# Tail of the MoE layer: order of the final-gain broadcast, the residual kept in PSUM, the last expert pair and the closing norm

A Trainium2 kernel in Tile, reviewed for correctness before it was run.

## The reference

~~~python
import numpy as np
import jax
import jax.numpy as jnp
from jax import lax
D_MODEL = 1024
BATCH = 1
SEQ = 512
DEPTH = 1
MIX = D_MODEL // 2
GM_CHUNK = 128
GM_GROUPS = 4
GM_GW = MIX // GM_GROUPS
CONV_WIDTH = 4
LRU_BLOCKS = 8
LRU_BW = MIX // LRU_BLOCKS
LRU_C = 8.0
N_HEADS = 8
HEAD_DIM = MIX // N_HEADS
N_KV = 2
HPG = N_HEADS // N_KV
CMP_LEN = 32
CMP_STRIDE = 16
SLC_LEN = 64
SLC_TOPN = 8
WIN = 512
Q_BLOCK = 128
NSA_Q = N_HEADS * HEAD_DIM
NSA_KV = N_KV * HEAD_DIM
POOL_WINDOWS = (2, 4, 8, 16)
POOL_GROUPS = len(POOL_WINDOWS)
POOL_GW = MIX // POOL_GROUPS
N_BRANCH = 4
N_GROUPS = 4
EXPERTS_PER_GROUP = 4
N_EXPERTS = N_GROUPS * EXPERTS_PER_GROUP
EXPERT_TOPK = 2
D_EXPERT = D_MODEL // 2
EPS = 1e-6
NEG_INF = -1e30
FORCE_SCORE = 1e6
IN_SPLITS = (MIX, MIX, MIX, MIX, NSA_Q, 6 * NSA_KV, 3 * N_HEADS, MIX, N_BRANCH * D_MODEL)
N_IN = sum(IN_SPLITS)
kernel_name = 'hybrid_gated_mixers_hier_moe'
def rms_norm(x, g):
    xf = x.astype(jnp.float32)
    y = xf * lax.rsqrt(jnp.mean(xf * xf, axis=-1, keepdims=True) + EPS)
    return (y * g.astype(jnp.float32)).astype(x.dtype)
def gmlp_mixer(u, v, v_norm_g, ws, bs):
    B, S, _ = u.shape
    nc = S // GM_CHUNK
    u = jax.nn.gelu(u)
    v = rms_norm(jax.nn.gelu(v), v_norm_g).reshape(B, nc, GM_CHUNK, GM_GROUPS, GM_GW)
    causal = jnp.tril(jnp.ones((GM_CHUNK, GM_CHUNK), dtype=bool))
    w = jnp.where(causal[None], ws, 0.0)
    mixed = jnp.einsum('gts,bnsgc->bntgc', w, v) + bs.T[:, :, None]
    return u * mixed.reshape(B, S, MIX)
def rglru_mixer(gate_in, x_in, conv_w, conv_b, wa, ba, wx, bx, lam):
    B, S, C = x_in.shape
    f32 = jnp.float32
    xp = jnp.pad(x_in, ((0, 0), (CONV_WIDTH - 1, 0), (0, 0)))
    xc = conv_b + sum(xp[:, k:k + S] * conv_w[k] for k in range(CONV_WIDTH))
    xb = xc.reshape(B, S, LRU_BLOCKS, LRU_BW)
    r = jax.nn.sigmoid(jnp.einsum('bshi,hij->bshj', xb, wa).reshape(B, S, C) + ba)
    i = jax.nn.sigmoid(jnp.einsum('bshi,hij->bshj', xb, wx).reshape(B, S, C) + bx)
    log_a = -LRU_C * r.astype(f32) * jax.nn.softplus(-lam.astype(f32))
    a = jnp.exp(log_a)
    b = jnp.sqrt(-jnp.expm1(2.0 * log_a)) * (i * xc).astype(f32)
    def combine(c1, c2):
        a1, b1 = c1
        a2, b2 = c2
        return a1 * a2, a2 * b1 + b2
    _, h = lax.associative_scan(combine, (a, b), axis=1)
    return jax.nn.gelu(gate_in) * h.astype(x_in.dtype)
def _gather_blocks(blocks, idx):
    return blocks[idx].reshape(idx.shape[0], -1, blocks.shape[-1])
_gather_bg = jax.vmap(jax.vmap(_gather_blocks))
def nsa_mixer(q, kv, gate_logits, cmp_pe, cmp_w1, cmp_w2):
    B, S, _ = q.shape
    f32 = jnp.float32
    scale = HEAD_DIM ** -0.5
    t_pos = jnp.arange(S)
    qh = q.reshape(B, S, N_KV, HPG, HEAD_DIM).transpose(0, 2, 3, 1, 4)
    kv = kv.reshape(B, S, 6, N_KV, HEAD_DIM).transpose(2, 0, 3, 1, 4)
    n_sub = CMP_LEN // CMP_STRIDE
    n_chunk = S // CMP_STRIDE
    n_cmp = n_chunk - n_sub + 1
    chunks = kv[0:2].reshape(2, B, N_KV, n_chunk, CMP_STRIDE, HEAD_DIM)
    blocks = jnp.concatenate([chunks[:, :, :, j:j + n_cmp] for j in range(n_sub)], axis=4)
    blocks = blocks + cmp_pe[:, None, None, None]
    flat = blocks.reshape(2, B, N_KV, n_cmp, CMP_LEN * HEAD_DIM)
    hid = jax.nn.gelu(jnp.einsum('cbgnf,cgfe->cbgne', flat, cmp_w1))
    kvc = jnp.einsum('cbgne,cged->cbgnd', hid, cmp_w2)
    k_c, v_c = kvc[0], kvc[1]
    cmp_end = jnp.arange(n_cmp) * CMP_STRIDE + (CMP_LEN - 1)
    cmp_mask = cmp_end[None, :] <= t_pos[:, None]
    s_c = jnp.einsum('bgjsd,bgnd->bgjsn', qh, k_c).astype(f32) * scale
    p_c = jax.nn.softmax(jnp.where(cmp_mask, s_c, NEG_INF), axis=-1)
    p_c = jnp.where(jnp.any(cmp_mask, axis=-1)[:, None], p_c, 0.0)
    o_cmp = jnp.einsum('bgjsn,bgnd->bgjsd', p_c.astype(q.dtype), v_c)
    n_slc = S // SLC_LEN
    topn = min(SLC_TOPN, n_slc)
    c_start = np.arange(n_cmp) * CMP_STRIDE
    s_start = np.arange(n_slc) * SLC_LEN
    overlap = ((c_start[:, None] <= s_start[None, :] + SLC_LEN - 1)
               & (c_start[:, None] + CMP_LEN - 1 >= s_start[None, :])).astype(np.float32)
    imp = jnp.einsum('bgjsn,nm->bgsm', p_c, jnp.asarray(overlap))
    blk = jnp.arange(n_slc)
    cur = t_pos // SLC_LEN
    causal_blk = blk[None, :] * SLC_LEN <= t_pos[:, None]
    forced = (blk[None, :] == 0) | (blk[None, :] == cur[:, None]) | (blk[None, :] == cur[:, None] - 1)
    score = jnp.where(forced, FORCE_SCORE, jnp.where(causal_blk, imp, -1.0))
    top_val, top_idx = lax.top_k(score, topn)
    top_ok = top_val >= 0.0
    nq = S // Q_BLOCK
    ks_blk = kv[2].reshape(B, N_KV, n_slc, SLC_LEN, HEAD_DIM)
    vs_blk = kv[3].reshape(B, N_KV, n_slc, SLC_LEN, HEAD_DIM)
    def slc_block(args):
        q_b, idx_b, ok_b, t_b = args
        k_sel = _gather_bg(ks_blk, idx_b)
        v_sel = _gather_bg(vs_blk, idx_b)
        k_pos = idx_b[..., None] * SLC_LEN + jnp.arange(SLC_LEN)
        ok = (ok_b[..., None] & (k_pos <= t_b[:, None, None])).reshape(B, N_KV, Q_BLOCK, -1)
        s = jnp.einsum('bgjqd,bgqkd->bgjqk', q_b, k_sel).astype(f32) * scale
        p = jax.nn.softmax(jnp.where(ok[:, :, None], s, NEG_INF), axis=-1)
        return jnp.einsum('bgjqk,bgqkd->bgjqd', p.astype(q_b.dtype), v_sel)
    q_blocks = qh.reshape(B, N_KV, HPG, nq, Q_BLOCK, HEAD_DIM).transpose(3, 0, 1, 2, 4, 5)
    idx_blocks = top_idx.reshape(B, N_KV, nq, Q_BLOCK, topn).transpose(2, 0, 1, 3, 4)
    ok_blocks = top_ok.reshape(B, N_KV, nq, Q_BLOCK, topn).transpose(2, 0, 1, 3, 4)
    o_slc = lax.map(slc_block, (q_blocks, idx_blocks, ok_blocks, t_pos.reshape(nq, Q_BLOCK)))
    o_slc = o_slc.transpose(1, 2, 3, 0, 4, 5).reshape(B, N_KV, HPG, S, HEAD_DIM)
    n_pad = WIN // Q_BLOCK
    band_len = Q_BLOCK * (n_pad + 1)
    kw = jnp.pad(kv[4], ((0, 0), (0, 0), (WIN, 0), (0, 0))).reshape(B, N_KV, nq + n_pad, Q_BLOCK, HEAD_DIM)
    vw = jnp.pad(kv[5], ((0, 0), (0, 0), (WIN, 0), (0, 0))).reshape(B, N_KV, nq + n_pad, Q_BLOCK, HEAD_DIM)
    band_k = jnp.concatenate([kw[:, :, j:j + nq] for j in range(n_pad + 1)], axis=3)
    band_v = jnp.concatenate([vw[:, :, j:j + nq] for j in range(n_pad + 1)], axis=3)
    qb = qh.reshape(B, N_KV, HPG, nq, Q_BLOCK, HEAD_DIM)
    s_w = jnp.einsum('bgjiqd,bgikd->bgjiqk', qb, band_k).astype(f32) * scale
    q_idx = jnp.arange(Q_BLOCK)
    k_idx = jnp.arange(band_len)
    delta = WIN + q_idx[:, None] - k_idx[None, :]
    k_abs = (jnp.arange(nq)[:, None] - n_pad) * Q_BLOCK + k_idx[None, :]
    win_mask = ((delta >= 0) & (delta < WIN))[None] & (k_abs >= 0)[:, None, :]
    p_w = jax.nn.softmax(jnp.where(win_mask, s_w, NEG_INF), axis=-1)
    o_win = jnp.einsum('bgjiqk,bgikd->bgjiqd', p_w.astype(q.dtype), band_v).reshape(B, N_KV, HPG, S, HEAD_DIM)
    g = jax.nn.sigmoid(gate_logits.reshape(B, S, N_KV, HPG, 3).transpose(4, 0, 2, 3, 1))[..., None]
    o = g[0] * o_cmp + g[1] * o_slc + g[2] * o_win
    return o.transpose(0, 3, 1, 2, 4).reshape(B, S, NSA_Q)
def pool_mixer(xd, pool_w, pool_scale):
    B, S, C = xd.shape
    f32 = jnp.float32
    xf = xd.astype(f32)
    csum = jnp.pad(lax.cumsum(xf, axis=1), ((0, 0), (1, 0), (0, 0)))
    t = jnp.arange(S)
    outs = []
    for gi, w in enumerate(POOL_WINDOWS):
        c = csum[:, :, gi * POOL_GW:(gi + 1) * POOL_GW]
        lower = jnp.pad(c[:, :S + 1 - w], ((0, 0), (w - 1, 0), (0, 0)))
        cnt = jnp.minimum(t + 1, w).astype(f32)[None, :, None]
        outs.append((c[:, 1:] - lower) / cnt - xf[:, :, gi * POOL_GW:(gi + 1) * POOL_GW])
    pooled = jnp.stack(outs, axis=2).astype(xd.dtype)
    mixed = jnp.einsum('bsgi,gij->bsgj', pooled, pool_w).reshape(B, S, C)
    return mixed * pool_scale
def hybrid_mixer(h, w_in, gm_norm_g, gm_ws, gm_b, conv_w, conv_b, lru_wa, lru_ba, lru_wx,
                 lru_bx, lru_lambda, cmp_pe, cmp_w1, cmp_w2, pool_w, pool_scale, w_branch, w_out):
    B, S, _ = h.shape
    proj = h @ w_in
    cuts = np.cumsum(IN_SPLITS)[:-1].tolist()
    u, v, gate_b, rec_b, q, kv, nsa_g, xd, mg = jnp.split(proj, cuts, axis=-1)
    y_a = gmlp_mixer(u, v, gm_norm_g, gm_ws, gm_b)
    y_b = rglru_mixer(gate_b, rec_b, conv_w, conv_b, lru_wa, lru_ba, lru_wx, lru_bx, lru_lambda)
    y_c = nsa_mixer(q, kv, nsa_g, cmp_pe, cmp_w1, cmp_w2)
    y_d = pool_mixer(xd, pool_w, pool_scale)
    ys = jnp.stack([y_a, y_b, y_c, y_d])
    branch = jnp.einsum('nbsc,ncd->bsnd', ys, w_branch)
    gates = jax.nn.sigmoid(mg.reshape(B, S, N_BRANCH, D_MODEL))
    merged = jnp.sum(gates * branch, axis=2)
    return merged @ w_out
def hier_moe(h, wr_g, br_g, wr_e, br_e, w_gate, w_up, w_down):
    B, S, D = h.shape
    f32 = jnp.float32
    t = h.reshape(-1, D)
    T = t.shape[0]
    grp_p = jax.nn.softmax((t @ wr_g + br_g).astype(f32), axis=-1)
    grp_w, grp_idx = lax.top_k(grp_p, 1)
    exp_logits = (t @ wr_e + br_e).astype(f32).reshape(T, N_GROUPS, EXPERTS_PER_GROUP)
    in_grp = jnp.einsum('tge,tg->te', exp_logits, jax.nn.one_hot(grp_idx[:, 0], N_GROUPS, dtype=f32))
    top_l, top_e = lax.top_k(in_grp, EXPERT_TOPK)
    top_w = jax.nn.softmax(top_l, axis=-1) * grp_w
    expert_id = grp_idx * EXPERTS_PER_GROUP + top_e
    combine = jnp.sum(jax.nn.one_hot(expert_id, N_EXPERTS, dtype=f32) * top_w[..., None], axis=1)
    hid = jax.nn.silu(jnp.einsum('td,edf->etf', t, w_gate)) * jnp.einsum('td,edf->etf', t, w_up)
    hid = hid * combine.T[:, :, None].astype(hid.dtype)
    out = jnp.einsum('etf,efd->td', hid, w_down)
    return out.reshape(B, S, D)
def setup_inputs(seed: int = 0) -> dict:
    key = jax.random.key(seed)
    ks = iter(jax.random.split(key, 40))
    f32 = jnp.float32
    L = DEPTH
    def nrm(shape, scale):
        return jax.random.normal(next(ks), shape, f32) * scale
    def gain(shape):
        return 1.0 + 0.02 * jax.random.normal(next(ks), shape, f32)
    a_c = jax.random.uniform(next(ks), (L, MIX), f32, minval=0.9, maxval=0.999)
    a0 = a_c ** (1.0 / LRU_C)
    lru_lambda = jnp.log(a0) - jnp.log1p(-a0)
    return {
        'x': nrm((BATCH, SEQ, D_MODEL), 1.0),
        'norm1_g': gain((L, D_MODEL)),
        'w_in': nrm((L, D_MODEL, N_IN), D_MODEL ** -0.5),
        'gm_norm_g': gain((L, MIX)),
        'gm_ws': nrm((L, GM_GROUPS, GM_CHUNK, GM_CHUNK), GM_CHUNK ** -0.5),
        'gm_b': gain((L, GM_GROUPS, GM_CHUNK)),
        'conv_w': nrm((L, CONV_WIDTH, MIX), CONV_WIDTH ** -0.5),
        'conv_b': nrm((L, MIX), 0.02),
        'lru_wa': nrm((L, LRU_BLOCKS, LRU_BW, LRU_BW), LRU_BW ** -0.5),
        'lru_ba': nrm((L, MIX), 0.02),
        'lru_wx': nrm((L, LRU_BLOCKS, LRU_BW, LRU_BW), LRU_BW ** -0.5),
        'lru_bx': nrm((L, MIX), 0.02),
        'lru_lambda': lru_lambda,
        'cmp_pe': nrm((L, 2, CMP_LEN, HEAD_DIM), 0.02),
        'cmp_w1': nrm((L, 2, N_KV, CMP_LEN * HEAD_DIM, HEAD_DIM), (CMP_LEN * HEAD_DIM) ** -0.5),
        'cmp_w2': nrm((L, 2, N_KV, HEAD_DIM, HEAD_DIM), HEAD_DIM ** -0.5),
        'pool_w': nrm((L, POOL_GROUPS, POOL_GW, POOL_GW), POOL_GW ** -0.5),
        'pool_scale': gain((L, MIX)),
        'w_branch': nrm((L, N_BRANCH, MIX, D_MODEL), MIX ** -0.5),
        'w_out': nrm((L, D_MODEL, D_MODEL), D_MODEL ** -0.5),
        'norm2_g': gain((L, D_MODEL)),
        'router_w_group': nrm((L, D_MODEL, N_GROUPS), D_MODEL ** -0.5),
        'router_b_group': nrm((L, N_GROUPS), 0.01),
        'router_w_expert': nrm((L, D_MODEL, N_EXPERTS), D_MODEL ** -0.5),
        'router_b_expert': nrm((L, N_EXPERTS), 0.01),
        'moe_w_gate': nrm((L, N_EXPERTS, D_MODEL, D_EXPERT), D_MODEL ** -0.5),
        'moe_w_up': nrm((L, N_EXPERTS, D_MODEL, D_EXPERT), D_MODEL ** -0.5),
        'moe_w_down': nrm((L, N_EXPERTS, D_EXPERT, D_MODEL), D_EXPERT ** -0.5),
        'final_norm_g': gain((D_MODEL,)),
    }
def reference(x, norm1_g, w_in, gm_norm_g, gm_ws, gm_b, conv_w, conv_b, lru_wa, lru_ba, lru_wx,
              lru_bx, lru_lambda, cmp_pe, cmp_w1, cmp_w2, pool_w, pool_scale, w_branch, w_out,
              norm2_g, router_w_group, router_b_group, router_w_expert, router_b_expert,
              moe_w_gate, moe_w_up, moe_w_down, final_norm_g):
    h = x
    for l in range(DEPTH):
        h = h + hybrid_mixer(rms_norm(h, norm1_g[l]), w_in[l], gm_norm_g[l], gm_ws[l], gm_b[l],
                             conv_w[l], conv_b[l], lru_wa[l], lru_ba[l], lru_wx[l], lru_bx[l],
                             lru_lambda[l], cmp_pe[l], cmp_w1[l], cmp_w2[l], pool_w[l],
                             pool_scale[l], w_branch[l], w_out[l])
        h = h + hier_moe(rms_norm(h, norm2_g[l]), router_w_group[l], router_b_group[l],
                         router_w_expert[l], router_b_expert[l], moe_w_gate[l], moe_w_up[l],
                         moe_w_down[l])
    return rms_norm(h, final_norm_g)
_drawn_inputs = setup_inputs
def setup_inputs(seed=0):
    import zlib
    import numpy as np
    out = dict(_drawn_inputs(seed))
    spreads = {}
    factors = {'norm1_g': 2.81,
     'gm_norm_g': 38.616,
     'gm_b': 23.065,
     'lru_ba': 58.361,
     'lru_bx': 58.638,
     'cmp_pe': 64.0,
     'pool_scale': 19.788,
     'router_b_group': 29.832,
     'router_b_expert': 58.68,
     'final_norm_g': 7.483,
     'conv_b': 5.801,
     'norm2_g': 8.0,
     'router_w_group': 2.7,
     'router_w_expert': 3.0}
    for name, (base, spread) in spreads.items():
        noise = np.random.default_rng([zlib.crc32(name.encode()), seed]).standard_normal(out[name].shape)
        drawn = base * np.exp(spread * noise) if base else spread * noise
        out[name] = jnp.asarray(drawn.astype(out[name].dtype))
    for name, factor in factors.items():
        out[name] = (out[name] * factor).astype(out[name].dtype)
    return out
~~~

## The kernel before

This version deadlocked:

~~~text
DeadlockException: Deadlock detected!
Tile b_7477 (needed by I-7478, InstMatmult from kernel.py::1423) is waiting for a slot of tag 'b' (without tag= or offset=, a tile's tag is its name) of pool 'ps2' (bufs=6); all of that tag's slots are held by b_7433, b_7434, b_7439, b_7440, b_7445, b_7446.
If the tiles on a line above must be live at the same time, raise bufs= for their tag or give some of them another tag.
  line 1520, in kernel: with _tile.TileContext(nc) as tc:
~~~

Parts that the change does not touch are left out, as marked.

~~~python
from collections import deque
from contextlib import ExitStack
import concourse.bass as bass
import concourse.tile as tile
from concourse import mybir
from concourse.bass import ds
from concourse._compat import with_exitstack
FT = mybir.dt.float32
FR = mybir.dt.float32r
BF = mybir.dt.bfloat16
I32 = mybir.dt.int32
U32 = mybir.dt.uint32
AF = mybir.ActivationFunctionType
OP = mybir.AluOpType
AX = mybir.AxisListType
PSUM = bass.MemoryType.PSUM
DRAM = bass.MemoryType.DRAM
NEG = -1e30
EPS = 1e-6
EX = dict(uv=3500, lt=3000, xd=0, lru=2000, c1=0, c2=0, mix=0, rb=0, kc=0, v=2000)
FILL = 4400
ORDER = ("kc kc hid ws kvc v c v v v c q q u c u u u xd mix c xd pool mix "
         "mix xd mix pool xd pool rb rb lru rb lru rb lru gb gb pool gb lru gb")
WARM = (30, 6, 6, 2, 0)
# ... lines 25 to 69 left out
def hybrid_layer_kernel(ctx, tc, x, norm1_g, w_in, gm_norm_g, gm_ws, gm_b, conv_w, conv_b, lru_wa,
# ... lines 71 to 75 left out
    V, A, PE, G, S = nc.vector, nc.scalar, nc.tensor, nc.gpsimd, nc.sync
    dbg = dbg or {}
    T, D, KD, NT = 512, 1024, 8, 4
    NE, CAP, FE = 16, 128, 512
    NF, NL, HC = 3, 8, 64
    YS, NONE = NL * CAP, 4096
    C_U, C_V, C_GB, C_RB, C_Q, C_KV, C_XD, C_MG = 0, 512, 1024, 1536, 2048, 2560, 3352, 3864
    MM = 216
    def bcast(ap, n):
        return bass.AP(tensor=ap.tensor, offset=ap.offset, ap=[[0, 128], [1, n]])
    consts = ctx.enter_context(tc.tile_pool(name="consts", bufs=1, side="left"))
    dram = ctx.enter_context(tc.tile_pool(name="dram", bufs=1, space=DRAM))
    HN = dram.tile([T, D], FT, name="HN")
    YE = dram.tile([YS, D], FT, name="YE")
    def const(shape, dtype, name):
        return consts.tile(shape, dtype, name=name)
    raw = ctx.enter_context(tc.tile_pool(name="raw", bufs=3, side="left"))
    hl = ctx.enter_context(tc.tile_pool(name="hl", bufs=3, side="left"))
    small = ctx.enter_context(tc.tile_pool(name="small", bufs=4, side="left"))
    rsm = ctx.enter_context(tc.tile_pool(name="rsm", bufs=2, side="left"))
# ... lines 96 to 104 left out
    def pair(shape, pool=None):
# ... lines 106 to 109 left out
        for nm in ("hi", "lo"):
            t = (pool or hl).tile([128, 1024], FR, name=nm)[:, :n]
            r.append(t.rearrange("p (k f) -> p k f", k=shape[1]))
        return r
    def mmb():
        return ps.tile([128, T], FT, name="mm", bufs=3)
    def atb():
        return ps.tile([128, T], FT, name="at", bufs=4)
    nT = ctx.enter_context(tc.tile_pool(name="nT", bufs=1, side="left"))
    nh = nT.tile([128, KD, T], FR, name="nh")
    nl = nT.tile([128, KD, T], FR, name="nl")
    s_y = ExitStack()
    yp = s_y.enter_context(tc.tile_pool(name="yp", bufs=1, side="left"))
    y = {b: yp.tile([128, 4, T], FT, name=f"y{b}") for b in "dbca"}
    s_pc = ExitStack()
    pcp = s_pc.enter_context(tc.tile_pool(name="pcp", bufs=1, side="right"))
    def pconst(shape, dtype, name):
        return pcp.tile(shape, dtype, name=name)
    s_pre = ExitStack()
    pre = s_pre.enter_context(tc.tile_pool(name="pre", bufs=1, side="right"))
    xin = pre.tile([128, NT, D], FT, name="xin")
    xr = x[0].rearrange("(t p) d -> p t d", p=128)
    g1r = pre.tile([KD, 128], FT, name="g1r")
# ... lines 133 to 135 left out
    def load_cols(c0, n, parts=1):
        r = raw.tile([128, 2048], FT, name="raw")[:, :KD * n].rearrange("p (k f) -> p k f", k=KD)
# ... lines 138 to 168 left out
    def rstd(dst, ssq, n):
        m = small.tile([128, 4], FT, name="ms")
# ... lines 171 to 177 left out
    ps0 = s_ps0.enter_context(tc.tile_pool(name="ps0", bufs=1, space=PSUM))
    xt = [ps0.tile([128, T], FT, name=f"xt{k}") for k in range(KD)]
# ... lines 180 to 182 left out
    def norm_s(t):
        junk = pre.tile([128, D], FT, name="junk", bufs=2)
# ... lines 185 to 202 left out
    MZ = pconst([128, T], FT, "MZ")
# ... lines 204 to 249 left out
    def t2(name="t2", bufs=13):
        return wk.tile([128, T], FT, name=name, bufs=bufs)
# ... lines 252 to 305 left out
    Q = {}
# ... lines 307 to 323 left out
    wk = s_p1.enter_context(tc.tile_pool(name="wk", bufs=1, side="right", reuse_waits="tile"))
    psA = ExitStack()
    ps = psA.enter_context(tc.tile_pool(name="ps1", bufs=1, space=PSUM, reuse_waits="tile"))
    vs = wk.tile([128, NT, 256], FT, name="vs")
    ga = wk.tile([128, NT, 24], FT, name="ga")
    w2bd = wk.tile([128, 2, 128], FT, name="w2bd")
    kcbd = wk.tile([128, 2, 64], FT, name="kcbd")
    vcbd = wk.tile([128, 2, 2, 128], FT, name="vcbd")
    hid = wk.tile([128, 2, 32], FT, name="hid")
# ... lines 333 to 363 left out
    def k_split(g, p):
        KH = [wk.tile([128, T], FR, name=f"KH{a}") for a in range(2)]
        KL = [wk.tile([128, T], FR, name=f"KL{a}") for a in range(2)]
# ... lines 367 to 377 left out
    def q_split(pr):
        qs = []
        for h in range(2):
            r_, o_ = slice(h * 64, h * 64 + 64), slice(64 - h * 64, 128 - h * 64)
            q = wk.tile([128, T], FR, name="QS", bufs=2)
# ... lines 383 to 413 left out
    def cmp_jobs(g):
# ... lines 415 to 423 left out
        def post1(p):
            pc = t2().rearrange("p (i h n) -> p i h n", i=NT, h=4)
            mx = wk.tile([128, NT, 4], FT, name="cmx", bufs=2)
            sm = wk.tile([128, NT, 4], FT, name="csm", bufs=2)
# ... lines 428 to 459 left out
    def w1_prep():
        for c in range(2):
            w1.append(raw.tile([128, 2048], FT, name="raw").rearrange("p (g l e) -> p g l e", g=2, l=16))
# ... lines 463 to 467 left out
    vss = small.tile([128, 4], FT, name="vss", bufs=1)
    vrs = small.tile([128, 4], FT, name="vrs", bufs=1)
# ... lines 470 to 548 left out
    pw = wk.tile([128, 4, 128], FT, name="pw")
    S.dma_start(pw, pool_w[0].rearrange("g i j -> i g j"))
    wab = wk.tile([128, 2, 4, 128], FT, name="wab")
# ... lines 552 to 555 left out
    PO = {}
    def xd_post(gi):
        def f(p):
            w = 2 << gi
            X = t2()
# ... lines 561 to 569 left out
            f_ = small.tile([128, 16], FT, name="pf")
# ... lines 571 to 584 left out
    XC, TH, BB = {}, {}, {}
# ... lines 586 to 669 left out
    def att_s(n):
        g, u, i, a = units[n]
        N = 128 * (i + 1)
        KH, KL = KK[g]
# ... lines 674 to 680 left out
    def att_max(n):
        g, u, i, a = units[n]
        N = 128 * (i + 1)
        d = U[n]
        mx = small.tile([128, 2], FT, name="mx", bufs=4)
        d["sm"] = small.tile([128, 2], FT, name="sm", bufs=4)
# ... lines 687 to 695 left out
    def att_norm(n):
        g, u, i, a = units[n]
        N = 128 * (i + 1)
# ... lines 699 to 704 left out
    def att_t(n):
        g, u, i, a = units[n]
        N = 128 * (i + 1)
# ... lines 708 to 718 left out
    def att_v(n):
# ... lines 720 to 722 left out
        if (i, a) == (0, 0):
            accs[pr] = ps.tile([128, T], FT, name="acc", bufs=1)
# ... lines 725 to 735 left out
    NU = len(units)
# ... lines 737 to 762 left out
    ps = ctx.enter_context(tc.tile_pool(name="ps2", bufs=1, space=PSUM, reuse_waits="tile"))
    def bank(tag="b", bufs=6):
        return ps.tile([128, T], FT, name=tag, bufs=bufs)
    rt = ctx.enter_context(tc.tile_pool(name="rt", bufs=1, side="right", reuse_waits="tile"))
    hl2 = ctx.enter_context(tc.tile_pool(name="hl2", bufs=1, side="right", reuse_waits="tile"))
    wbx = ctx.enter_context(tc.tile_pool(name="wbx", bufs=1, side="right", reuse_waits="tile"))
    xmp = ctx.enter_context(tc.tile_pool(name="xmp", bufs=1, side="right", reuse_waits="tile"))
    xm = xmp.tile([128, NT * D], FT, name="xm")
    macc = xm.rearrange("p (k t) -> p k t", k=KD)
    x1 = xm.rearrange("p (t d) -> p t d", t=NT)
    mgp = ctx.enter_context(tc.tile_pool(name="mgp", bufs=1, side="right", reuse_waits="tile"))
    mhl = [mgp.tile([128, 2, KD, 128], FR, name=f"m{t}") for t in range(NT)]
    s_ac = ExitStack()
    acp = s_ac.enter_context(tc.tile_pool(name="acp", bufs=1, side="right", reuse_waits="tile"))
    s_wl = ExitStack()
    wo = []
    def wo_load(hf, q):
        r = raw.tile([128, 2048], FT, name="raw").rearrange("p (k f) -> p k f", k=4)
# ... lines 781 to 785 left out
    for bi, b in enumerate(order):
        br = "abcd".index(b)
        yh = acp.tile([128, 4, T], FR, name="yh", bufs=1)
        yl = acp.tile([128, 4, T], FR, name="yl", bufs=1)
# ... lines 790 to 793 left out
        if bi == 3:
            s_y.close()
            wlp = s_wl.enter_context(tc.tile_pool(name="wlp", bufs=1, side="left", reuse_waits="tile"))
            wo.append([wlp.tile([128, KD, 512], FR, name=n) for n in ("woh", "wol")])
            wo.append([nh, nl])
        for dblk in range(2):
            r_wb = (wbx.tile([128, 2048], FT, name="wbx") if bi + dblk else raw.tile([128, 2048], FT, name="raw"))
# ... lines 801 to 803 left out
            for d2 in range(2):
# ... lines 805 to 809 left out
                for d1 in range(2):
# ... lines 811 to 815 left out
                    tg = acp.tile([128, T], FT, name="tg", bufs=2)
# ... lines 817 to 826 left out
                    if not bi + dt_:
                        V.memset(acp.tile([128, 64], FT, name="gap"), 0.0)
# ... lines 829 to 836 left out
    wop = s_wo.enter_context(tc.tile_pool(name="wop", bufs=1, side="right", reuse_waits="tile"))
    for q in range(2):
        wo_load(1, q)
    wb = [[raw.tile([128, 2048], FT, name="raw")] for _ in range(3)] + [[wbx.tile([128, 2048], FT, name="wbx")]]
    def hl_pair(pool):
        return [pool.tile([128, 1024], FT, name=n) for n in ("hi", "lo")]
# ... lines 843 to 847 left out
    g2b = wop.tile([128, D], FT, name="g2b")
    G.dma_start(g2b, bcast(norm2_g[0], D))
    fgc = rt.tile([128, KD], FT, name="fgc")
    g2c = wop.tile([128, KD], FT, name="g2c")
    wr = wop.tile([128, KD, 24], FT, name="wr")
    br_ = wop.tile([128, 24], FT, name="br")
# ... lines 854 to 863 left out
    e16_i = wop.tile([128, 16], I32, name="e16_i")
    G.iota(e16_i, pattern=[[1, 16]], base=0, channel_multiplier=0)
    e16 = wop.tile([128, 16], FT, name="e16")
    V.tensor_copy(e16, e16_i)
    g16_i = wop.tile([128, 4, 4], I32, name="g16_i")
    G.iota(g16_i, pattern=[[1, 4], [0, 4]], base=0, channel_multiplier=0)
    g16 = wop.tile([128, 16], FT, name="g16")
    V.tensor_copy(g16, g16_i.rearrange("p a b -> p (a b)"))
    du_i = wop.tile([128, NT, 2], I32, name="du_i")
    G.iota(du_i, pattern=[[128, NT], [0, 2]], base=1, channel_multiplier=1)
    idx = rt.tile([128, NT, 2], I32, name="idx")
    ow = rt.tile([128, NT, 2, NE], FT, name="ow")
    pcs, ovs = [rt.tile([128, NT, 2], FT, name=n) for n in ("pcs", "ovs")]
    lz = rt.tile([128, 2, NT, 2], FT, name="lz")
    efs, rows = lz[:, 0], lz[:, 1]
    V.tensor_copy(rows, du_i)
    V.memset(rsm.tile([128, 32], FT, name="gap"), 0.0)
    cnt = rt.tile([128, 16], I32, name="cnt")
    cmax = rt.tile([128, 1], I32, name="cmax")
    ws = rt.tile([128, NE], FT, name="ws")
    Msel = [rt.tile([128, 16], BF, name=f"Msel{t}") for t in range(NT)]
    ss2 = wop.tile([128, NT, 2], FT, name="ss2")
    rs2 = rt.tile([128, NT], FT, name="rs2")
# ... lines 887 to 932 left out
    def wo_mm(t, hf):
# ... lines 934 to 939 left out
        jk = wop.tile([128, 512], FT, name="jk2", bufs=2)
        sumsq(ss2[:, t, hf:hf + 1], xs, jk)
    XS, MS = {}, {}
# ... lines 943 to 949 left out
    def sm(n, w):
        return rsm.tile([128, w], FT, name=n)
# ... lines 952 to 960 left out
    def r_top(t, p):
# ... lines 962 to 966 left out
        gi8 = rsm.tile([128, 8], U32, name="gi8")
# ... lines 968 to 975 left out
        ei8 = rsm.tile([128, 8], U32, name="ei8")
# ... lines 977 to 980 left out
        OH = rsm.tile([128, 2, 16], FT, name="OH")
# ... lines 982 to 994 left out
    def r_pos(t):
# ... lines 996 to 1000 left out
        sel = wop.tile([128, 128], FT, name="sel", bufs=4)
# ... lines 1002 to 1034 left out
    wbp = ctx.enter_context(tc.tile_pool(name="wbp", bufs=1, side="left", reuse_waits="tile"))
    wb += [[wbp.tile([128, 2048], FT, name=f"wb{i}")] for i in range(4)]
    load(len(wb))
    pend = []
    for t in range(NT):
# ... lines 1040 to 1045 left out
        wb.append([mgp.tile([128, 2048], FT, name=f"m{t}")])
# ... lines 1047 to 1072 left out
    ep = ctx.enter_context(tc.tile_pool(name="ep", bufs=2, side="right", reuse_waits="tile"))
    def x_tile(i, n, dt=FR):
        return ep.tile([128, KD, 128], dt, name=f"X{n}{i}", bufs=1)
    def h_tile(n, dt=FR):
        return ep.tile([128, 4, 128], dt, name=f"H{n}", bufs=1)
    XQ = [[x_tile(i, n) for n in "HL"] for i in range(2)]
    HQ = [h_tile(n) for n in "HL"]
    Ht = [ep.tile([128, FE], FT, name=f"H{i}", bufs=1) for i in range(2)]
# ... lines 1081 to 1088 left out
    def xsplit(q, p):
        XH, XL = q
# ... lines 1091 to 1107 left out
    def h_tr(H):
# ... lines 1109 to 1111 left out
        HH, HL = HQ
# ... lines 1113 to 1137 left out
    def places():
# ... lines 1139 to 1142 left out
        for k, d, n in ((key, cnt[:, NF:NL], NL - NF), (nk, cnt[:, NL:], NE - NL)):
            v8 = sm("g8", 8)
            i8 = rsm.tile([128, 8], U32, name="gi8")
# ... lines 1146 to 1156 left out
    def place_rows(p):
        key, nk, v1, v2 = KEYS
        wp, wd = sm("pen", 16), sm("e8", 8)
        fl = rsm.tile([128, 2, 16], FT, name="OH")
        it = CB["id"] = rsm.tile([128, 2, 16], I32, name="OH")
# ... lines 1162 to 1214 left out
        V.tensor_scalar(ef, rw, -1.0, float(NONE), op0=OP.mult, op1=OP.add)
        V.tensor_tensor(ef, ef, ov, op=OP.mult)
        V.tensor_tensor(rw, rw, ef, op=OP.add)
        V.tensor_copy(idx.rearrange("p t c -> p (t c)"), rw)
        V.tensor_scalar(rw, rw, -float(YS), None, op0=OP.add)
    def nextx(e):
        n = e + 1
        if n < NL:
            q[n] = xt(xl[n], XQ[n % 2])
        else:
            d = x_tile(0, "HL"[(n - NL) // 2 % 2], FT)
            for a in range(2):
                p = bank()
                for k in range(4):
                    c = (a * 4 + k) * 128
                    PE.transpose(p[:, k * 128:(k + 1) * 128], xl[n][:, c:c + 128], ident)
                o = d[:, a * 4:a * 4 + 4].rearrange("p k t -> p (k t)")
                (A.activation(o, p, AF.Copy) if a else V.tensor_copy(o, p))
            for h in range(2):
                q[n + 1 - h] = d[:, :, h * HC:h * HC + HC]
        m = n + XA - 1 if n < NL else n + 2 * (XA - 1)
        if m >= NL > n:
            m = NL + 2 * (m - NL)
        if m < NE:
            xl[m] = x_load(m)
    feed()
    q = {0: XQ[0]}
    after.append(xsplit(q[0], x0).ins)
    with tc.issue_after(after[0]):
        places()
        row_table()
    A.activation(small.tile([128, 1], FT, name="sil"), q[0][0][:, 4, :1].bitcast(FT), AF.Silu)
    XA = 3
    ph = Yt[1].rearrange("p (a s) -> p a s", s=CAP)
    for i in range(2 * NT):
        G.tensor_scalar(ph[:, i], slot, pcs[:, i // 2, i % 2:i % 2 + 1], None, op0=OP.is_equal)
    feed(4)
    after.clear()
    pgu, H, hq, Y, YQ = {}, {}, {}, {}, []
    def run_up(k, e, js):
        if js[0] == 0:
            pgu[k] = bank()
        for j in js:
            up_mm(pgu[k], q[e], take(), j)
        if js[-1] == 3 and k == "U":
            V.tensor_tensor(H[e], H[e], pgu[k], op=OP.mult)
        elif js[-1] == 3:
            H[e] = Ht[e % 2]
            A.activation(H[e], pgu[k], AF.Silu)
    def h_half(e, s):
        p = bank()
        for c in range(2):
            PE.transpose(p[:, c * 128:(c + 1) * 128], H[e][:, s * 256 + c * 128:s * 256 + c * 128 + 128], ident)
        o = [v[:, 2 * s:2 * s + 2].rearrange("p k t -> p (k t)") for v in HQ]
        split(o[0], o[1], p[:, :256])
    def up_halves(e):
        g, p, n = [], [bank(), bank()], [0, 0]
        for s, j in ((0, 0), (0, 1), (1, 0), (0, 2), (0, 3), (1, 1), (1, 2), (1, 3)):
            if j == len(g):
                feed(1)
                g.append(ready.popleft()[1])
            up_mm(p[s][:, :256], q[e], [v[:, :, s * 256:s * 256 + 256] for v in g[j]], j)
            n[s] += 1
            feed(min(2, 4 - len(g) + min(n)))
            if j == 3:
                c = slice(s * 256, s * 256 + 256)
                V.tensor_tensor(H[e][:, c], H[e][:, c], p[s][:, :256], op=OP.mult)
            if (s, j) == (1, 2):
                h_half(e, 0)
        hq[e] = HQ
    def run_dn(e, mid=None):
        po = [bank("x0", 2) for _ in range(2)]
        for j in range(4):
            dn_mm(po, hq[e], take(), j)
            if mid and not j:
                mid()
        Y[e] = Yt[e % 3]
        for hf in range(2):
            A.activation(Y[e][:, hf * 512:hf * 512 + 512], po[hf], AF.Copy, scale=(CB[0] if e else ws)[:, e:e + 1])
        G.dma_start(YE[e * CAP:e * CAP + CAP], Y[e])
    def s_up(k, e, js):
        if js[0] == 0:
            pgu[k] = bank()
        p = pgu[k]
        for j in js:
            i, w = raw_piece()
            for k2 in range(2):
                for h in range(2):
                    PE.matmul(p[h * HC:h * HC + HC, :256], q[e][:, 2 * j + k2],
                              w[:, k2 * 512 + h * 256:k2 * 512 + h * 256 + 256], start=j + k2 == 0,
                              stop=j == 3 and k2 == 1, skip_group_check=True)
            done(i)
        if js[-1] == 3 and k == "U":
            V.tensor_tensor(H[e], H[e], p[:, :256], op=OP.mult)
        elif js[-1] == 3:
            H[e] = Ht[e % 2][:, :256]
            A.activation(H[e], p[:, :256], AF.Silu)
    def s_tr(e):
        p = bank()
        for c in range(2):
            PE.transpose(p[:, c * 128:c * 128 + 128], H[e][:, c * 128:c * 128 + 128], ident)
        d = h_tile("HL"[e % 2], FT)[:, :2]
        A.activation(d.rearrange("p k t -> p (k t)"), p[:, :256], AF.Copy)
        hq[e] = [d[:, j % 2, j // 2 * HC:j // 2 * HC + HC] for j in range(4)]
    def pair_dn(i):
        po = [bank("x0", 2) for _ in range(2)]
        feed(8)
        r = [ready.popleft() for _ in range(8)]
        for j in range(4):
            v = [r[j // 2 * 4 + 2 * h + j % 2] for h in range(2)]
            for hf in range(2):
                for h in range(2):
                    PE.matmul(po[hf][h * HC:h * HC + HC], hq[NL + 2 * i + 1 - h][j],
                              v[h][1][:, hf * 512:hf * 512 + 512], start=j == 0, stop=j == 3, skip_group_check=True)
            for k, _ in v:
                done(k)
        YQ[:] = [x_tile(1, n).rearrange("p k f -> p (k f)") for n in "HL"]
        w = CB[1][:, i:i + 1]
        for hf in range(2):
            c = slice(hf * 512, hf * 512 + 512)
            A.activation(YQ[0][:, c], po[hf], AF.Copy, scale=w)
            V.scalar_tensor_tensor(YQ[1][:, c], po[hf], w, YQ[0][:, c].bitcast(FT), op0=OP.mult, op1=OP.subtract)
    XB, XP = [], {}
    def x1_split():
        XB.append(WT[0][:, 0, :128])
        A.activation(XB[0], ident, AF.Copy)
        XB.extend(v.rearrange("p (t a) f -> p t (a f)", t=NT) for v in (nh, nl))
        for t in range(NT):
            split(XB[1][:, t], XB[2][:, t], x1[:, t])
    def x1_mm(t):
        XP[t] = [bank() if t + 1 < NT else bank("x0", 2) for _ in range(2)]
        for hf, p in enumerate(XP[t]):
            for v in XB[1:]:
                PE.matmul(p, XB[0], v[:, t, hf * 512:hf * 512 + 512], start=v is XB[1], stop=False)
    PT, WT = [], []
    def pair_sel(i):
        if not i:
            PT.append(Yt[0].rearrange("p (a t s) -> p a t s", a=2, t=NT))
            WT.append(hl2.tile([128, 1024], FR, name="lo").rearrange("p (a t) -> p a t", a=2))
        d, w, r = PT[0][:, i % 2], WT[0][:, i % 2], sm("g8", 8).rearrange("p (t c) -> p t c", c=2)
        V.tensor_scalar(r, rows, -128.0 * (3 - i), None, op0=OP.add)
        for t in range(NT):
            V.tensor_scalar(d[:, t], slot, r[:, t, 0:1], None, op0=OP.is_equal)
            V.scalar_tensor_tensor(d[:, t], slot, r[:, t, 1:2], d[:, t], op0=OP.is_equal, op1=OP.add)
        p = bank()
        for t in range(NT):
            PE.transpose(p[:, t * 128:(t + 1) * 128], d[:, t], ident)
        A.activation(w, p, AF.Copy)
        return w
    def back(w, t):
        for hf in range(2):
            p = XP[t][hf] if t in XP else bank()
            c = slice(hf * 512, hf * 512 + 512)
            for j in range(2):
                PE.matmul(p, w[:, t * 128:(t + 1) * 128], YQ[j][:, c], start=t not in XP and j == 0, stop=j == 1)
            if t not in XP:
                V.tensor_tensor(x1[:, t, c], x1[:, t, c], p, op=OP.add)
    def gather():
        for c in range(2):
            for t in range(NT):
                G.indirect_dma_start(out=x1[:, t], out_offset=None, in_=YE, compute_op=OP.add,
                                     in_offset=bass.IndirectOffsetOnAxis(ap=idx[:, t, c:c + 1], axis=0),
                                     bounds_check=YS - 1, oob_is_err=False)
    for e in range(NE):
        up, i = run_up if e < NL else s_up, (e - NL) // 2
        up("G", e, range(4) if e < 2 else range(2))
        if e == 0:
            p = bank()
            for k in range(2 * NT):
                PE.matmul(p[:, :32], ph[:, k], tw[:, k], start=k == 0, stop=k == 2 * NT - 1)
            place_rows(p)
            up_halves(0)
            run_dn(0, lambda: h_half(0, 1))
            nextx(0)
            continue
        if e > 1:
            if e <= NL:
                hq[e - 1] = h_tr(H[e - 1])
            else:
                s_tr(e - 1)
            up("G", e, range(2, 4))
        if e < NL or (e - NL) % 2 and e + 1 < NE:
            nextx(e)
        if e == NL - 1:
            token_rows()
        if 1 < e <= NL:
            run_dn(e - 1)
        if e == NL:
            gather()
        if e > NL and (e - NL) % 2 == 0:
            pair_dn(i - 1)
        up("U", e, range(4))
        if e >= NL and (e - NL) % 2:
            wsel = pair_sel(i)
        elif e > NL:
            for t in range(NT):
                back(wsel, t)
        if e == NE - 2:
            x1_split()
    s_tr(NE - 1)
    for t in range(NT - 1):
        x1_mm(t)
    old = [w[0] for w in (wb[i % len(wb)] for i in range(len(order), len(order) + len(wb))) if len(w) == 1]
    fgb = old[0][:, :D]
    def final_g():
        for h in range(2):
            p = bank()
            for k in range(4):
                PE.matmul(p[:, k * 128:k * 128 + 128], fgc[:, 4 * h + k, None].to_broadcast([128, 128]), ident,
                          start=True, stop=True)
            A.activation(fgb[:, h * 512:h * 512 + 512], p, AF.Copy)
    pair_dn(3)
    FN = {}
    fin = [w[:, h * D:h * D + D] for w in old[1:4] for h in range(2)]
    def norm_s(t):
        s3 = small.tile([128, 2], FT, name="s3")
        for h in range(2):
            c = slice(h * 512, h * 512 + 512)
            A.activation(fin[4 + t % 2][:, c], XP[t][h] if XP else x1[:, t, c], AF.Square, scale=1.0 / 32, accum_out=s3[:, h:h + 1])
        FN[t] = s3
    def norm_r(t):
        s3, r3 = FN[t], small.tile([128, 1], FT, name="r3")
        V.tensor_scalar(r3, s3[:, 0:1], EPS, s3[:, 1:2], op0=OP.add, op1=OP.add)
        A.activation(r3, r3, AF.Sqrt)
        V.reciprocal(r3, r3)
        FN[t] = r3
    def put(t):
        o = fin[t]
        for h in range(2):
            c = slice(h * 512, h * 512 + 512)
            V.scalar_tensor_tensor(o[:, c], XP[t][h] if XP else x1[:, t, c], FN[t], fgb[:, c], op0=OP.mult, op1=OP.mult)
            S.dma_start(out[0, t * 128:(t + 1) * 128, c], o[:, c])
    s_man.enter_context(tc.manual_schedule(engines={V.engine}))
    final_g()
    sq = small.tile([128, 1], FT, name="sq")
    A.activation(sq, fgb[:, :1], AF.Square)
    A.activation(sq, sq, AF.Sqrt)
    for t in range(NT):
        if t + 1 == NT:
            x1_mm(t)
        back(wsel, t)
        norm_s(t)
        if t:
            norm_r(t - 1)
        if t > 1:
            put(t - 2)
    put(2)
    norm_r(3)
    put(3)
    s_man.close()
    many = nc.values_load(cmax[0:1, 0:1], min_val=0, max_val=16 * T)
    XP.clear()
    with tc.If(many > 0):
        for t in range(NT):
            back(wsel, t)
        V.tensor_tensor(ow, ow, ovs[:, :, :, None].to_broadcast([128, NT, 2, NE]), op=OP.mult)
        Xf = hl_pair(hl)
        XQ = [[x_tile(i, n) for n in "HL"] for i in range(2)]
        HQ[:] = [h_tile(n) for n in "HL"]
        with tc.For_i(0, NE, 1) as e:
            ws = [[wload(w[0, ds(e, 1)].rearrange("o k f -> (o k) f"), h) for h in range(2)]
                  for w in (moe_w_gate, moe_w_up, moe_w_down)]
            for c, t in [(c, t) for c in range(2) for t in range(NT)]:
                X = Xf[t % 2]
                S.dma_start(X, HN[t * 128:t * 128 + 128])
                q_ = xt(X, XQ[t % 2])
                gu = [bank() for _ in range(2)]
                for i in range(2):
                    for j in range(4):
                        up_mm(gu[i], q_, gsplit(ws[i][j // 2][j % 2]), j)
                H_ = Ht[t % 2]
                A.activation(H_, gu[0], AF.Silu)
                V.tensor_tensor(H_, H_, gu[1], op=OP.mult)
                hq_ = h_tr(H_)
                po = [bank("x0", 2) for _ in range(2)]
                for j in range(4):
                    dn_mm(po, hq_, gsplit(ws[2][j // 2][j % 2]), j)
                for hf in range(2):
                    xs = x1[:, t, hf * 512:hf * 512 + 512]
                    V.scalar_tensor_tensor(xs, po[hf], ow[:, t, c, ds(e, 1)], xs, op0=OP.mult, op1=OP.add)
        S.dma_start(fgb, bcast(final_norm_g, D))
        for t in range(NT):
            norm_s(t)
            norm_r(t)
            put(t)
_INS = ['x', 'norm1_g', 'w_in', 'gm_norm_g', 'gm_ws', 'gm_b', 'conv_w', 'conv_b', 'lru_wa', 'lru_ba', 'lru_wx',
        'lru_bx', 'lru_lambda', 'cmp_pe', 'cmp_w1', 'cmp_w2', 'pool_w', 'pool_scale', 'w_branch', 'w_out',
        'norm2_g', 'router_w_group', 'router_b_group', 'router_w_expert', 'router_b_expert', 'moe_w_gate',
        'moe_w_up', 'moe_w_down', 'final_norm_g']
_OUTS = [((1, 512, 1024), 'float32')]
def kernel(**inputs):
    import numpy as _np
    import concourse.bacc as _bacc
    import concourse.tile as _tile
    from concourse import mybir as _mybir
    from concourse.bass_utils import run_bass_kernel_spmd as _run
    nc = _bacc.Bacc("TRN2", target_bir_lowering=False, num_devices=1)
    arrays, args = {}, []
    for name in _INS:
        a = _np.ascontiguousarray(inputs[name])
        arrays[f"in_{name}_dram"] = a
        args.append(nc.dram_tensor(f"in_{name}_dram", a.shape, _mybir.dt.from_np(a.dtype), kind="ExternalInput").ap())
    for i, (shape, dtype) in enumerate(_OUTS):
        dt = _mybir.dt.from_np(_np.dtype(dtype))
        args.append(nc.dram_tensor(f"out_{i}_dram", shape, dt, kind="ExternalOutput").ap())
    with _tile.TileContext(nc) as tc:
        hybrid_layer_kernel(tc, *args)
    r = _run(nc, [arrays], core_ids=[0])
    got = tuple(r.results[0][f"out_{i}_dram"] for i in range(len(_OUTS)))
    return got[0]
~~~

## The change

The last expert pair is added to the residual inside PSUM: `x1_mm` copies `x1` into banks through an identity matmul, `back` accumulates the pair onto it, and the final norm reads the sum straight from PSUM. Six banks of tag `b` and two of tag `x0` hold the four token tiles. The change builds the broadcast final gain `fgb` before the residual takes its banks, so that `final_g` can borrow two `b` banks and give them back. It also moves this work out of the section in which the Vector engine keeps program order.

~~~diff
--- before.py
+++ after.py
@@ -1411,10 +1411,8 @@
                 back(wsel, t)
         if e == NE - 2:
             x1_split()
     s_tr(NE - 1)
-    for t in range(NT - 1):
-        x1_mm(t)
     old = [w[0] for w in (wb[i % len(wb)] for i in range(len(order), len(order) + len(wb))) if len(w) == 1]
     fgb = old[0][:, :D]
     def final_g():
         for h in range(2):
@@ -1422,8 +1420,11 @@
             for k in range(4):
                 PE.matmul(p[:, k * 128:k * 128 + 128], fgc[:, 4 * h + k, None].to_broadcast([128, 128]), ident,
                           start=True, stop=True)
             A.activation(fgb[:, h * 512:h * 512 + 512], p, AF.Copy)
+    final_g()
+    for t in range(NT - 1):
+        x1_mm(t)
     pair_dn(3)
     FN = {}
     fin = [w[:, h * D:h * D + D] for w in old[1:4] for h in range(2)]
     def norm_s(t):
@@ -1444,9 +1445,8 @@
             c = slice(h * 512, h * 512 + 512)
             V.scalar_tensor_tensor(o[:, c], XP[t][h] if XP else x1[:, t, c], FN[t], fgb[:, c], op0=OP.mult, op1=OP.mult)
             S.dma_start(out[0, t * 128:(t + 1) * 128, c], o[:, c])
     s_man.enter_context(tc.manual_schedule(engines={V.engine}))
-    final_g()
     sq = small.tile([128, 1], FT, name="sq")
     A.activation(sq, fgb[:, :1], AF.Square)
     A.activation(sq, sq, AF.Sqrt)
     for t in range(NT):
~~~

## The check

The check is the build for the chip, then a run in the instruction-level simulator with its race detector on. The run must end, and the outputs must be finite and agree with the reference within bounds. The ways it can end:

A. it passes
B. a data race: two accesses to the same memory (SBUF, PSUM or DRAM) that nothing orders, a PSUM bank conflict among them
C. a semaphore race: a wait that different increments can meet, or an increment or clear that is not ordered with a wait and can change what the wait sees
D. deadlock or hang: instructions wait on each other for ever, whether the build finds the cycle, the simulator stops, or the run times out
E. NaN or inf turns up in an output or on the way
F. wrong values: finite, but they differ from the reference by more than the check allows
G. a read of memory that was never written or still holds another tile's data, or an access out of bounds
H. the build refuses the kernel: no space, an operand or instruction that the hardware rules do not allow, or a check of the builder such as low-precision accumulation
I. the chip stops the program with an error

## The review, before the run

**PSUM slots, tag `b` (6).** In the earlier version `x1_mm(0..2)` took all six slots. `final_g` then asked for a seventh, while the six could only be freed by `put`, which reads `fgb`.

The order is now `s_tr(15)` (1 tile), `final_g` (2), then XP[0], XP[1] and XP[2] (6).
- The `s_tr` tile ends with its `A.activation`, and each `final_g` tile ends with the copy into `fgb`. The `pgu` tiles end with the write or multiply of `H`. None of these waits for an XP tile.
- After the six are held, `pair_dn(3)` asks only for `bank("x0", 2)`.
- `x1_mm(3)` also takes `x0`, and `back` takes `XP[t][hf] if t in XP`. `norm_s`, `norm_r` and `put` take no bank.
- The next `b` request is `back` inside `tc.If`, after `XP.clear()`. By then each XP tile has had its last read in `put`.

**Tag `x0` (2).** The `po` tiles of `pair_dn(3)` end with its activation and `scalar_tensor_tensor`, both ahead of the manual section. XP[3] follows them. 6 + 2 = 8 banks, the whole PSUM.

**`fgb` written earlier.** This place deserves the least trust. `fgb = old[0][:, :D]` is a weight buffer, and it is now written before `pair_dn(3)` consumes its pieces.
- `old` starts at the buffer of load `len(order) - len(wb)`. At two loads per matrix there should be 96 loads.
- `pair_dn(3)` pops 8 pieces, which is the last four loads, 92 to 95.
- The visible single-tile entries of `wb` number 3 + 1 + 4 + 4 = 12, plus some two-tile entries, so the ring starts at load 84 or earlier.
- Skipping a few two-tile entries still leaves `old[0]` short of 92. Its last reader is then at or before `U` of expert 15.
- No later load ahead of the overflow branch targets it, since that load would have index 96 or more.
- `fin` uses `old[1:4]`, but only after `pair_dn(3)`.

The helpers `feed` and `done` are not shown, so some doubt remains here.

**Residual operands.** `x1_split` runs at e = 14, after the `back` of pair 2.
- Nothing changes `x1` between that point and the tail. At e = 15 only `pair_sel(3)` runs.
- The identity sits in `WT[0][:, 0, :128]`. `pair_sel(3)` writes `WT[0][:, 1]`, so the identity survives.
- `nh` and `nl` hold the hi/lo parts. The small experts multiply raw pieces, so no weight split should need these tiles by then.

**Accumulation.** `x1_mm` starts with `start=v is XB[1]`, adds the low part, and leaves the group open. `back` uses `start=t not in XP and j == 0`, which is False, and stops at j = 1. Each group owns a full bank. The Trainium skill's PSUM page says a starting matmul clears the written bits of its own bank and quadrants only, so the other banks' groups are not disturbed.

**`final_g`.** `fgc` broadcast as the stationary operand against `ident` gives the gain on every row. The four starts in one bank are harmless because nothing accumulates across them.

**Manual section.** `final_g` has only PE and Scalar work, so moving it out changes no Vector order. The Vector order is `norm_r(0)`, `norm_r(1)`, `put(0)`, `norm_r(2)`, `put(1)`, `put(2)`, `norm_r(3)`, `put(3)`. Each needs only earlier results. `s3` and `r3` have four slots for four tiles.

**Numerics.** `scale=1.0 / 32` squared is 1/1024, so the two accumulators sum to the mean square. The hi/lo split keeps the residual close to fp32. `put` has one PSUM input. The overflow branch adds pair 3 to the untouched `x1`, reloads `fgb` and repeats the norm, so nothing is counted twice.

**Build.** The earlier version traced completely and stopped in slot scheduling. The same instructions are now issued in another order.

Chances: A 86%, B 2%, C 1%, D 4%, E 1%, F 3%, G 1%, H 1%, I 1%.
Forecast: A

## The result

The version deadlocked.

~~~text
DeadlockException: Deadlock detected!
Tile XH1_7612 (needed by I-7616, BassTileLoopBlock from kernel.py::1474) is waiting for a slot of tag 'XH1' (without tag= or offset=, a tile's tag is its name) of pool 'ep' (bufs=1); all of that tag's slots are held by XH1_7481.
If the tiles on a line above must be live at the same time, raise bufs= for their tag or give some of them another tag.
  line 1520, in kernel: with _tile.TileContext(nc) as tc:
~~~

## The repair

A later version passed the same check. Against the failing version:

~~~diff
--- before.py
+++ after.py
@@ -1463,19 +1463,19 @@
     put(3)
     s_man.close()
     many = nc.values_load(cmax[0:1, 0:1], min_val=0, max_val=16 * T)
     XP.clear()
     with tc.If(many > 0):
         for t in range(NT):
             back(wsel, t)
         V.tensor_tensor(ow, ow, ovs[:, :, :, None].to_broadcast([128, NT, 2, NE]), op=OP.mult)
         Xf = hl_pair(hl)
-        XQ = [[x_tile(i, n) for n in "HL"] for i in range(2)]
+        XQ = [[x_tile(0, n) for n in "HL"]] * 2
         HQ[:] = [h_tile(n) for n in "HL"]
         with tc.For_i(0, NE, 1) as e:
             ws = [[wload(w[0, ds(e, 1)].rearrange("o k f -> (o k) f"), h) for h in range(2)]
                   for w in (moe_w_gate, moe_w_up, moe_w_down)]
             for c, t in [(c, t) for c in range(2) for t in range(NT)]:
                 X = Xf[t % 2]
                 S.dma_start(X, HN[t * 128:t * 128 + 128])
                 q_ = xt(X, XQ[t % 2])
                 gu = [bank() for _ in range(2)]
~~~

## Why

**Where the tool points.** Counted from the repair's hunk, kernel.py::1474 is `with tc.For_i(0, NE, 1) as e:` inside `with tc.If(many > 0):`. The waiter is that whole loop block. It needs a new tile of tag `XH1`, which `x_tile` creates with `bufs=1` under the name `X{n}{i}`.

**Holder and waiter in code order.**
1. `pair_dn(3)` runs `YQ[:] = [x_tile(1, n).rearrange("p k f -> p (k f)") for n in "HL"]` and writes both tiles. This is the last `x_tile(1, ...)` before the If, so with one slot taken in code order the holder XH1_7481 is this `YQ[0]`.
2. The tail loop calls `back(wsel, t)`, whose matmuls read `YQ[j][:, c]`.
3. Inside the If, `back(wsel, t)` is called for all four token tiles again. It reads the same `YQ`, because the overflow branch must add the last pair to the plain `x1`.
4. Still inside the If, `XQ = [[x_tile(i, n) for n in "HL"] for i in range(2)]` asks for `XH0`, `XL0`, `XH1` and `XL1`. They are first written by `xt(X, XQ[t % 2])` in the loop, so the loop block must obtain the slots.

The earlier tile, `YQ[0]`, holds the only `XH1` slot. Its last readers are in the If, and the later tile wants the slot in the same If.

**Why the slot does not come free.** The reads in step 3 do precede the loop. The loop also updates `x1`, which `back` has just updated, so the loop comes after them in any case. The wait is endless if a tile made before the If and read inside it is not released until the If ends. The If is scheduled as one unit, and it cannot end while its own loop waits. This release rule is inferred; the message names the waiter, the slot and its holder, not why the slot stays held.

The other `ep` and PSUM tiles seen to be requested again fit the inference. The last visible readers before the new request are the `s_up` matmuls of experts 12 and 13 for tag `XH0` and of experts 14 and 15 for tag `XL0`, before the If. The tiles of tags `HH` and `HL` were last read in `pair_dn(3)`. The `b` and `x0` banks were last read by `put`.

**What the change did.** It moved `final_g()` ahead of `x1_mm`, and the first deadlock, on tag `b`, is gone. It did not touch the If branch or `YQ`. The same collision was already printed in the earlier version, but that build stopped on the bank first. That the earlier version would have met it too is not run separately.

**The repair.** Its one changed line is `XQ = [[x_tile(0, n) for n in "HL"]] * 2`. Of the X tags the branch now asks only for `XH0` and `XL0`, whose earlier tiles have no visible reader in the If. `XH1` and `XL1` stay with `YQ` to the end.

This is a cure: the conflicting request no longer exists. The price is that the overflow loop uses one X pair for both parities of `t`, so the next token tile's split must wait for the previous one's matmuls. The main path is unchanged.

**Not settled.** `XL1` has the same holder, readers and request, but the tool names only `XH1`. Whether it alone would also deadlock is not run. Nor is a version that copies `YQ` or completes the last add before the If.

## On a chip

Nothing reaches the chip, since the builder stops while it hands out slots. On the printed code, the `YQ` reads in `back` all come before the loop's first write to the new X tiles, so reusing those bytes, with the write held until those reads have finished, would do no harm to the data. This rests on the code and the tool message.

## The review in hindsight

The review cleared the PSUM tags correctly: the bank deadlock did not return. It stopped short in two places.

Under "Build" it says: "The earlier version traced completely and stopped in slot scheduling. The same instructions are now issued in another order." That is right about tracing, but it does not clear the slot requests behind the stop, and the review counted slots for `b`, `x0`, `s3` and `r3`, not for the tags of `ep`. A build that stops at its first deadlock has not shown that later slot requests succeed, and the If branch came after that stop.

Under "Numerics" it says: "The overflow branch adds pair 3 to the untouched `x1`". That is right as numerics, but the second use of `back` was seen without following its operand into the slot count. `back` reads `YQ`, which is `x_tile(1, n)`, in a pool tag with `bufs=1`. Three lines below the `back` call, `x_tile(i, n) for n in "HL"] for i in range(2)` asks for the same tag.

Counting the `ep` tags over the If as carefully as the `b` tag would have shown one slot, a tile still read in the block, and a new request in the same block. That would have raised D well above 4%, even without the release rule being stated.

## What to carry to other kernels

When a change removes one reported slot deadlock, count every later slot request again in all pools, because the build had not got past the first stop. Look hardest at conditional blocks: if a tile made before the block is read inside it, and the block asks for the same tag with no spare buffer, suspect a deadlock even when the read comes first in code order. Giving the block a tag whose earlier tiles are finished before it starts removed the wait here.
